# Transformer blocks with attention, RWKV mixing, gating and routed experts

A Trainium2 kernel in Tile, and a series of changes to it. Each change is traced through the code, then its result is given.

The kernel carves most of its SBUF tiles out of two large arena tiles, `arena` and `arena_r`, and streams weights through rings of raw and split pieces. `split_act` writes an fp32 operand as a high part on ScalarE and a remainder on VectorE, and `mm3` adds three TensorE products of those parts into a PSUM tile. PSUM tiles come from two pools, `ps` and `pc`, with four banks each. In `second_mixer` the `attention` and `gate` methods are generators: a loop over `attention` steps it and draws one step of the chained `gate` generators each time, and a second loop drains the rest. Tile orders writers and readers by the accesses of the instructions that the Python code issues, and it gives a PSUM tile its slot at its first write.

## The inputs

The reference program's inputs, by name, type and shape:

~~~text
x: float32 [1, 256, 1024]
norm_mix: float32 [2, 1024]
norm_ffn: float32 [2, 1024]
norm_final: float32 [1024]
a_w_in: float32 [1, 1024, 4096]
a_v_gain: float32 [1, 2048]
a_w_s: float32 [1, 8, 128, 128]
a_b_s: float32 [1, 8, 128]
a_w_out: float32 [1, 2048, 1024]
b_w_in: float32 [1, 1024, 3072]
b_conv_w: float32 [1, 4, 1536]
b_conv_b: float32 [1, 1536]
b_w_a: float32 [1, 6, 256, 256]
b_b_a: float32 [1, 6, 256]
b_w_x: float32 [1, 6, 256, 256]
b_b_x: float32 [1, 6, 256]
b_lambda: float32 [1, 1536]
b_w_out: float32 [1, 1536, 1024]
f_w_up: float32 [2, 1024, 6144]
f_conv_w: float32 [2, 3, 6144]
f_conv_b: float32 [2, 6144]
f_w_down: float32 [2, 3072, 1024]
c_2: float32 [1, 1024]
ada_w_2: float32 [1, 1024, 6144]
ada_b_2: float32 [1, 6144]
mix_norm_g_2: float32 [1, 1024]
w_in_2: float32 [1, 1024, 4936]
kv_norm_g_2: float32 [1, 256]
w_kv_up_2: float32 [1, 256, 1024]
q_norm_g_2: float32 [1, 64]
k_norm_g_2: float32 [1, 64]
rwkv_mu_2: float32 [1, 1824]
rwkv_w0_2: float32 [1, 512]
rwkv_w2_2: float32 [1, 64, 512]
rwkv_a0_2: float32 [1, 512]
rwkv_a2_2: float32 [1, 64, 512]
rwkv_g2_2: float32 [1, 160, 512]
rwkv_k_k_2: float32 [1, 512]
rwkv_k_a_2: float32 [1, 512]
rwkv_r_k_2: float32 [1, 8, 64]
rwkv_ln_w_2: float32 [1, 512]
rwkv_ln_b_2: float32 [1, 512]
w_branch_attn_2: float32 [1, 512, 1024]
w_branch_rwkv_2: float32 [1, 512, 1024]
w_out_2: float32 [1, 1024, 1024]
moe_norm_g_2: float32 [1, 1024]
router_group_w_2: float32 [1, 1024, 4]
router_expert_w_2: float32 [1, 1024, 32]
router_expert_bias_2: float32 [1, 32]
expert_w_gate_2: float32 [1, 32, 1024, 512]
expert_w_up_2: float32 [1, 32, 1024, 512]
expert_w_down_2: float32 [1, 32, 512, 1024]
~~~

## The kernel

This version passes the check below. Parts that the changes do not touch are left out, as marked.

~~~python
import math
from contextlib import ExitStack, contextmanager
from itertools import chain
import concourse.bass as bass
import concourse.tile as tile
from concourse import mybir
F32 = mybir.dt.float32
F32R = mybir.dt.float32r
I32 = mybir.dt.int32
AF = mybir.ActivationFunctionType
ALU = mybir.AluOpType
AX = mybir.AxisListType
PSUM = bass.MemoryType.PSUM
S = 256
D = 1024
NT = 2
TT = (slice(0, 128), slice(128, 256))
HS = (slice(0, 64), slice(64, 128))
class Arena:
    SMALL = 1000
    def __init__(self, t, a=0, n=None):
        self.t, self.now = t, 0
        self.gaps = [(a, a + (n or t.shape[1]), 0)]
    def take(self, n):
        n = -(-n // 8) * 8
        fits = []
        for i, (a, _, _) in enumerate(self.gaps):
            end, when, j = a, 0, i
            while j < len(self.gaps) and self.gaps[j][0] <= end and end < a + n:
# ... lines 30 to 48 left out
    def __init__(self, net, af=None):
        self.net, self.tags, self.af = net, {}, af or net.af
    def tile(self, shape, dtype=F32, name="", bufs=1):
        words = math.prod(shape[1:])
        arena = self.net.ar if dtype == F32R else self.af
        rec = self.tags.setdefault(name, [arena, [], 0])
        if len(rec[1]) < bufs:
            rec[1].append((arena.take(words), words))
        a, n = rec[1][rec[2] % bufs]
        assert n == words
        rec[2] += 1
        return view(arena.t[:shape[0], a:a + words], shape[1:], dtype)
    def drop(self, *names):
        for name in names:
            arena, slots, _ = self.tags.pop(name)
            for a, n in slots:
                arena.give(a, n)
# ... lines 66 to 73 left out
def flat(t):
    n = len(t.shape) - 1
    names = " ".join("abcde"[:n])
    return t.rearrange(f"p {names} -> p ({names})") if n > 1 else t
class Net:
    F_WORDS, R_WORDS = 31872, 16384
    def __init__(self, nc, tc, ctx, A, out, taps=None):
        self.nc, self.tc, self.A, self.out, self.taps = nc, tc, A, out, taps or {}
        E = ctx.enter_context
        self.const = E(tc.tile_pool(name="const", bufs=1))
        self.small = E(tc.tile_pool(name="small", bufs=2))
        self.ps = E(tc.tile_pool(name="ps", bufs=4, space=PSUM))
        self.pc = E(tc.tile_pool(name="pc", bufs=4, space=PSUM))
        self.dram = E(tc.tile_pool(name="dram", bufs=1, space=bass.MemoryType.DRAM))
        self.af = Arena(E(tc.tile_pool(name="f32", bufs=1)).tile([128, self.F_WORDS], F32, name="arena"))
        self.rstack = E(ExitStack())
        self.ar = Arena(self.rstack.enter_context(tc.tile_pool(name="f32r", bufs=1)).tile(
            [128, self.R_WORDS], F32R, name="arena_r"))
        self.uid = 0
        self.base = Scope(self)
        self.places = {"raw": [[], 0], "split": [[], 0]}
        self.x = [self.base.tile([128, D], name=f"x{t}") for t in range(NT)]
        self.hT = tuple(self.base.tile([128, 8, S], F32R, name=n) for n in ("hT_h", "hT_l"))
        self.setup()
    def nm(self, s):
        self.uid += 1
        return f"{s}_{self.uid}"
    def psum(self):
        return self.ps.tile([128, 512], F32, tag="ps", name=self.nm("ps"))
    def bank(self):
        return self.pc.tile([128, 512], F32, tag="pc", name=self.nm("pc"))
    @contextmanager
    def scope(self, af=None):
        s = Scope(self, af)
        yield s
        s.drop(*list(s.tags))
    def part(self, p, n, name):
        p.tile([128, n], name=name)
        return Arena(self.af.t, p.tags[name][1][0][0], n)
    def stile(self, n, tag, dtype=F32, bufs=2):
        return self.small.tile([128, n], dtype, tag=tag, name=self.nm(tag), bufs=bufs)
# ... lines 115 to 120 left out
    def tapT(self, name, parts):
        if name in self.taps:
            for i, z in enumerate(parts):
                self.nc.sync.dma_start(self.taps[name][i].rearrange("(a p) t -> p a t", p=128), z.bitcast(F32))
    def setup(self):
        nc, c = self.nc, self.const
        it = c.tile([128, 128], I32, name="it")
        nc.gpsimd.iota(it, pattern=[[1, 128]], base=0, channel_multiplier=-1)
        self.ident = c.tile([128, 128], F32, name="ident")
        nc.vector.tensor_scalar(self.ident, it, 0.0, None, op0=ALU.is_equal)
        self.tril = c.tile([128, 128], F32, name="tril")
        nc.vector.tensor_scalar(self.tril, it, 0.0, None, op0=ALU.is_le)
    def columns(self, name, parts):
        nc = self.nc
        total = sum(p.shape[0] for p in parts)
        dst = self.const.tile([128, total], F32, name=name)
# ... lines 137 to 155 left out
    def pk_col(self, ap, name):
        t = self.const.tile([128, ap.shape[0] // 128], F32, name=name)
# ... lines 158 to 163 left out
    PIECE = 1024
    def ring(self, raw, split):
        for kind, n in (("raw", raw), ("split", split)):
            slots = self.places[kind][0]
            arena, words = (self.af, self.PIECE) if kind == "raw" else (self.ar, 2 * self.PIECE)
            while len(slots) > n:
                arena.give(slots.pop(0), words)
            while len(slots) < n:
                slots.append(arena.take(words))
# ... lines 173 to 176 left out
    def load_raw(self, src):
# ... lines 178 to 181 left out
        return v
    def wload(self, src):
        a, b = src.shape[1], src.shape[2]
        step = self.PIECE // b
        assert -(-a // step) <= len(self.places["split"][0])
        out = []
        for a0 in range(0, a, step):
            m = min(step, a - a0)
            raw = self.load_raw(src[:, a0:a0 + m])
            o = self.place("split")
            parts = [view(self.ar.t[:, o + i * self.PIECE:o + i * self.PIECE + m * b], (m, b), F32R) for i in range(2)]
            self.split_act(parts[0], parts[1], raw)
            out += [(parts[0][:, i], parts[1][:, i]) for i in range(m)]
        return out
    def w_in(self, w, c0, n):
        return w.rearrange("(p k) n -> p k n", p=128)[:, :, c0:c0 + n]
    def w_rows(self, w, k0, nk, c0, n):
        return w[k0 * 128:(k0 + nk) * 128, c0:c0 + n].rearrange("(a p) b -> p a b", p=128)
    def mm3(self, acc, a, b, first, last):
        nc = self.nc
        (ah, al), (bh, bl) = a, b
        kw = dict(skip_group_check=True)
        nc.tensor.matmul(acc, ah, bh, start=first, stop=False, **kw)
        nc.tensor.matmul(acc, ah, bl, start=False, stop=False, **kw)
        nc.tensor.matmul(acc, al, bh, start=False, stop=last, **kw)
    def tok(self, xT, k, t):
        return tuple(z[:, k, TT[t]] for z in xT)
    def blk(self, xT, k):
        return tuple(z[:, k] for z in xT)
    def col(self, w, j, n=128):
        return tuple(z[:, j * 128:j * 128 + n] for z in w)
    def feats(self, banks, src, xT, widths=None):
        widths = widths or [128] * (src.shape[2] // 128)
        last = src.shape[1] - 1
        for k, wk in enumerate(self.wload(src)):
            for j, n in enumerate(widths):
                o = banks[j // 2][:n, (j % 2) * S:(j % 2 + 1) * S]
                self.mm3(o, self.col(wk, j, n), self.blk(xT, k), k == 0 and j % 2 == 0, k == last)
    def split_act(self, hi, lo, src):
        self.nc.scalar.activation(hi, src, AF.Copy)
        self.nc.vector.tensor_tensor(lo, src, hi.bitcast(F32), ALU.subtract)
# ... lines 223 to 244 left out
    def squares(self, x):
        with self.scope() as p:
            return [[self.sums(x[t], n, p.tile([128, 512], name="junk", bufs=2)) for n in range(2)] for t in range(NT)]
    def norm_T(self, x, ss, gcol, shcol=None):
        nc = self.nc
        hi, lo = self.hT
        with self.scope() as p:
            banks = [self.psum().rearrange("p (a b) -> p a b", b=S) for _ in range(4)]
            for t in range(NT):
                r = self.rms(ss[t])
                xs = p.tile([128, D], name="xs", bufs=2)
                for n in range(2):
                    nc.vector.tensor_scalar(xs[:, n * 512:(n + 1) * 512], x[t][:, n * 512:(n + 1) * 512], r, None, op0=ALU.mult)
                for k in range(8):
                    nc.tensor.transpose(banks[k // 2][:, k % 2, TT[t]], xs[:, k::8], self.ident)
            for k in range(8):
                ps, g = banks[k // 2][:, k % 2], gcol[:, k:k + 1]
                if shcol is None:
                    nc.scalar.activation(hi[:, k], ps, AF.Copy, scale=g)
                    nc.vector.scalar_tensor_tensor(lo[:, k], ps, g, hi[:, k].bitcast(F32), op0=ALU.mult, op1=ALU.subtract)
                else:
                    s = shcol[:, k:k + 1]
                    full = p.tile([128, S], name="full", bufs=2)
                    nc.vector.tensor_scalar(full, ps, g, s, op0=ALU.mult, op1=ALU.add)
                    self.split_act(hi[:, k], lo[:, k], full)
        return hi, lo
    def transpose_split(self, src, nb, hi, lo, t):
        nc = self.nc
        for b0 in range(0, nb, 4):
# ... lines 274 to 278 left out
            self.split_act(hi[sl], lo[sl], ps[:, :m])
    def out_proj(self, acc, items, first, last):
        order = [(t, i) for t in range(NT) for i in items] if last else [(t, i) for i in items for t in range(NT)]
        for t, it in order:
            yk, wk = it
            for n in range(2):
                self.mm3(acc[t][n], yk(t), tuple(z[:, n * 512:(n + 1) * 512] for z in wk),
                         first and it is items[0], last and it is items[-1])
    def items(self, yT, w, k0, nk):
        ws = self.wload(self.w_rows(w, k0, nk, 0, D))
        return [((lambda t, k=k: self.tok(yT, k, t)), ws[k]) for k in range(nk)]
    def banks(self):
        return [[self.bank() for _ in range(2)] for _ in range(NT)]
    def residual(self, acc, gate=None):
        tt = self.nc.vector.tensor_tensor
        ss = []
        with self.scope() as p:
            for t in range(NT):
                ss.append([])
                for n in range(2):
                    sl = slice(n * 512, (n + 1) * 512)
                    src = acc[t][n]
                    if gate is not None:
                        src = p.tile([128, 512], name="gated", bufs=2)
                        tt(src, acc[t][n], gate[:, sl], ALU.mult)
                    tt(self.x[t][:, sl], self.x[t][:, sl], src, ALU.add)
                    ss[t].append(self.sums(self.x[t], n, p.tile([128, 512], name="junk", bufs=2)))
        return ss
    def mixer_a(self, hT):
        nc, A = self.nc, self.A
        w_in, w_out = A["a_w_in"][0], A["a_w_out"][0]
        with self.scope() as p:
            gain = self.bcast_row(A["a_v_gain"][0], p.tile([128, 2048], name="vgain"))
            bs = self.columns("a_bs", [A["a_b_s"][0]])
            ws = p.tile([128, 8, 128], name="ws")
            nc.scalar.dma_start(ws, A["a_w_s"][0].rearrange("g t s -> t g s"))
            wsT = p.tile([128, 8, 128], name="wsT")
            v = [p.tile([128, 2048], name=f"v{t}") for t in range(NT)]
            ssv = [p.tile([128, 4], name=f"ssv{t}") for t in range(NT)]
# ... lines 318 to 323 left out
            for n in range(4):
                for t, acc in enumerate(z_chunk(2048 + 512 * n)):
                    dst = v[t][:, n * 512:(n + 1) * 512]
                    nc.scalar.activation(dst, acc, AF.Gelu_apprx_tanh)
                    nc.scalar.activation(p.tile([128, 512], name="junk"), dst, AF.Square, accum_out=ssv[t][:, n:n + 1])
# ... lines 329 to 342 left out
            def mix(m, uu):
                y = tuple(p.tile([128, 4, S], F32R, name=s, bufs=2) for s in ("yh", "yl"))
                for t in range(NT):
                    pm = self.psum()
                    for j in range(2):
                        g = 2 * m + j
                        nc.tensor.matmul(pm[:, j * 256:(j + 1) * 256], wsT[:, g], v[t][:, g * 256:(g + 1) * 256],
                                         start=True, stop=True)
                    for j in range(2):
                        sl = slice(j * 256, (j + 1) * 256)
                        nc.vector.scalar_tensor_tensor(uu[t][:, sl], pm[:, sl], bs[:, 2 * m + j:2 * m + j + 1],
                                                       uu[t][:, sl], op0=ALU.add, op1=ALU.mult)
                    self.transpose_split(uu[t], 4, y[0], y[1], t)
                return y
            u, y, acc_o = {}, {}, None
            for n in range(6):
                if n < 4:
                    u[n] = []
                    for acc in z_chunk(512 * n):
                        ut = p.tile([128, 512], name="u", bufs=4)
# ... lines 363 to 377 left out
    def ffn(self, hT, layer, side):
# ... lines 379 to 382 left out
        with self.scope() as p:
            acc, hd = None, {}
            for s in range(13):
                if s < 12:
                    gv = [p.tile([128, 2, S], name=n, bufs=2) for n in ("gate", "val")]
# ... lines 388 to 393 left out
                    hd[s] = tuple(p.tile([128, 2, S], F32R, name=n, bufs=2) for n in ("hh", "hl"))
# ... lines 395 to 405 left out
    def mixer_b(self, hT, side):
# ... lines 407 to 412 left out
        with self.scope() as p:
            T = lambda n, bufs=1: p.tile([128, 4, S], name=n, bufs=bufs)
            R = lambda n: (lambda z: (z[:, 0], z[:, 1]))(p.tile([128, 2, 4, S], F32R, name=n))
# ... lines 416 to 463 left out
    def lru_setup(self):
# ... lines 465 to 480 left out
        c4, c2, ha, hx = (c.tile([128, 12], F32, name=n) for n in ("c4", "c2", "hba", "hbx"))
# ... lines 482 to 486 left out
    def first_block(self):
# ... lines 488 to 503 left out
        with self.scope() as self.mod_scope:
# ... lines 505 to 519 left out
            with self.scope() as p:
                g = self.bcast_row(A["norm_final"], p.tile([128, D], name="g_final"))
# ... lines 522 to 525 left out
    MOD_ORDER = (2, 3, 0, 1, 4, 5, 8, 9, 6, 7, 10, 11)
    def mod_setup(self):
# ... lines 528 to 532 left out
        self.c_b = c.tile([128, 8, 32], F32, name="c_b")
# ... lines 534 to 537 left out
        self.sel4 = c.tile([128, 1], F32, name="sel4")
        nc.vector.tensor_scalar(self.sel4, ip, 0.0, None, op0=ALU.is_equal)
        self.mod = self.dram.tile([1, 6 * D], F32, name="mod")
        self.mod_todo, self.mod_ready = list(self.MOD_ORDER), []
        self.ada_b = c.tile([12, 512], F32, name="ada_b")
        nc.scalar.dma_start(self.ada_b, A["ada_b_2"].rearrange("o (n f) -> (o n) f", n=12))
    def mod_load(self):
# ... lines 545 to 547 left out
        for half in range(2):
            t = self.mod_scope.tile([128, 4, 512], name="ada", bufs=5)
# ... lines 550 to 556 left out
    def mod_steps(self, n, psum=None):
        nc, psum = self.nc, psum or self.bank
        for _ in range(n):
# ... lines 560 to 568 left out
            part = self.mod_scope.tile([128, 512], name="mpart", bufs=2)
            nc.scalar.copy(part, ps)
            row = self.mod_scope.tile([1, 512], name="mrow", bufs=2)
# ... lines 572 to 576 left out
    def mod_vec(self, i):
        return self.mod[0, i * D:(i + 1) * D]
    def mod_cols(self, shift, scale, gain, name):
        sc, sh, g = self.pk_col(self.mod_vec(scale), f"{name}_sc"), self.pk_col(self.mod_vec(shift), f"{name}_sh"), \
            self.pk_col(gain, f"{name}_g")
        self.nc.vector.scalar_tensor_tensor(g, sc, 1.0, g, op0=ALU.add, op1=ALU.mult)
        return g, sh
    UNIT = 4160
    def setup2(self):
        nc, A, c = self.nc, self.A, self.const
        self.a_img = self.dram.tile([32, self.UNIT], F32, name="a_img")
        self.x_img = [self.dram.tile([32, self.UNIT], F32, name=f"x_img{i}") for i in range(2)]
        with self.scope() as p:
            z = p.tile([128, self.UNIT // 4], name="zero")
# ... lines 591 to 598 left out
        self.rd = c.tile([128, 27], F32, name="rd")
# ... lines 600 to 604 left out
        self.qkg = c.tile([128, 2], F32, name="qkg")
        for i, n in enumerate(("q_norm_g_2", "k_norm_g_2")):
            for h in range(2):
                nc.scalar.dma_start(self.qkg[HS[h], i:i + 1], A[n].rearrange("o d -> d o"))
        nc.vector.tensor_scalar(self.qkg[:, 0:1], self.qkg[:, 0:1], 0.125, None, op0=ALU.mult)
        self.kvg = self.pk_col(A["kv_norm_g_2"][0], "kvg")
    def setup_rwkv(self):
# ... lines 612 to 624 left out
        self.m_pair = c.tile([128, 2, 64], F32, name="m_pair")
        ts(self.m_pair[:, 0], d, fr, hi[:, 2:3], op0=ALU.is_gt, op1=ALU.mult)
        ts(self.m_pair[:, 1], d, fr, None, op0=ALU.is_ge)
        self.m_off = c.tile([128, 64], F32, name="m_off")
# ... lines 629 to 631 left out
        self.cmask = c.tile([128, S], F32, name="cmask")
        nc.vector.memset(self.cmask, 1.0)
        nc.vector.memset(self.cmask[:, 0:S:64], 0.0)
        self.hones = c.tile([128, 128], F32, name="hones")
        for h in range(2):
            ts(self.hones[:, HS[h]], d, 0.0, hi[:, h:h + 1], op0=ALU.mult, op1=ALU.add)
        self.hsel = c.tile([128, 4, 8], F32, name="hsel")
# ... lines 639 to 641 left out
        self.hexp = c.tile([8, 4, 128], F32, name="hexp")
# ... lines 643 to 646 left out
    def mix(self, dst, ps, m, n=128):
        nc = self.nc
        nc.scalar.activation(dst, ps, AF.Copy, scale=self.rd[:n, m:m + 1])
        nc.vector.scalar_tensor_tensor(dst[:, 1:], ps[:, :S - 1], self.rc[:n, m:m + 1], dst[:, 1:],
                                       op0=ALU.mult, op1=ALU.add)
    def w2(self, c0, n):
        return self.w_in(self.A["w_in_2"][0], c0, n)
    def rwkv_low(self, sg, a, g, q):
        nc, A = self.nc, self.A
        with self.scope(q) as q:
            lw, la, lg, lt = (q.tile([128, 512], name=n) for n in ("lw", "la", "lg", "lt"))
            for t in (lw, la, lt):
                nc.gpsimd.memset(t, 0.0)
            nc.scalar.dma_start(lw[:64], A["rwkv_w2_2"][0])
            nc.scalar.dma_start(la[64:], A["rwkv_a2_2"][0])
            nc.scalar.dma_start(lg, A["rwkv_g2_2"][0, :128])
            nc.scalar.dma_start(lt[:32], A["rwkv_g2_2"][0, 128:])
            xwa, xg, xt = (q.tile([128, S], name=n) for n in ("xwa", "xg", "xt"))
            nc.gpsimd.memset(xt, 0.0)
            ps, ps2 = self.psum(), self.psum()
            self.feats([ps, ps2], self.w2(2600, 288), self.hT, [128, 128, 32])
            self.mix(xwa, ps[:, :S], 12)
            self.mix(xg, ps[:, S:], 13)
            self.mix(xt[:32], ps2[:32, :S], 14, 32)
            nc.scalar.activation(xwa[:64], xwa[:64], AF.Tanh)
            for t in (xg, xt[:32]):
                nc.scalar.activation(t, t, AF.Tanh, scale=0.5)
                nc.scalar.activation(t, t, AF.Copy, scale=0.5, bias=0.5)
            for i, (t, l) in enumerate(((sg, lw), (a, la), (g, None))):
                for half in range(2):
                    ps = self.bank()
                    for j in range(2):
                        b = 2 * half + j
                        o, cs = ps[:, j * S:(j + 1) * S], slice(b * 128, (b + 1) * 128)
                        if l is not None:
                            nc.tensor.matmul(o, l[:, cs], xwa, start=True, stop=True)
                            nc.scalar.activation(t[:, b], o, AF.Tanh, scale=0.5, bias=self.rd[:, 15 + 4 * i + b:16 + 4 * i + b])
                        else:
                            nc.tensor.matmul(o, lg[:, cs], xg, start=True, stop=False)
                            nc.tensor.matmul(o, lt[:, cs], xt, start=False, stop=True)
                    if l is None:
                        nc.scalar.copy(flat(t[:, 2 * half:2 * half + 2]), ps)
            for t in (sg, a):
                nc.scalar.activation(t, t, AF.Copy, scale=0.5, bias=0.5)
    def rwkv_proj(self, t, i):
        banks = [self.psum(), self.psum()]
        self.feats(banks, self.w2(1064 + 512 * i, 512), self.hT)
        for b in range(4):
            self.mix(t[:, b], banks[b // 2][:, (b % 2) * S:(b % 2 + 1) * S], 4 * i + b)
    def rwkv_prep(self, p, z, KR, KB, bon, k, v, sg, a):
        nc = self.nc
# ... lines 698 to 700 left out
        tt, ts = nc.vector.tensor_tensor, nc.vector.tensor_scalar
        kk, r = KR[:, 0], KR[:, 1]
        tmp = z.tile([128, 4, S], name="rw_tmp")
        cum = sg
        for b in range(4):
            nc.vector.tensor_tensor_scan(cum[:, b], self.cmask, sg[:, b], 0.0, ALU.mult, ALU.add)
        mid, e0 = z.tile([128, 16], name="rw_mid"), z.tile([128, 16], name="rw_e0")
        end = p.tile([128, 16], name="rw_end")
# ... lines 709 to 715 left out
        for b in range(4):
            nc.scalar.activation(tmp[:, b], k[:, b], AF.Square, scale=rc[:, 23 + b:24 + b])
            nc.scalar.activation(kk[:, b], k[:, b], AF.Copy, scale=rc[:, 23 + b:24 + b])
        ps = self.bank()
        for t in range(NT):
            for b in range(4):
                nc.tensor.matmul(ps[:, 8 * t:8 * t + 8], tmp[:, b, TT[t]], self.hsel[:, b], start=b == 0, stop=b == 3)
        ss, rt, nt = (z.tile([128, 16], name=f"rw_{n}") for n in ("ss", "rt", "nt"))
        ts(ss, ps[:, :16], 1e-24, None, op0=ALU.max)
        self.newton(rt, ss, nt)
        rn = z.tile([8, S], name="rw_rn")
        ps = self.bank()
        for t in range(NT):
            nc.tensor.transpose(ps[:8, TT[t]], rt[:, 8 * t:8 * t + 8], self.ident)
        nc.vector.tensor_copy(rn, ps[:8, :S])
        for b in range(4):
            nc.scalar.activation(tmp[:, b], a[:, b], AF.Identity, scale=rc[:, 27 + b:28 + b], bias=rd[:, 23 + b:24 + b])
        tt(k, k, tmp, ALU.mult)
        for h in range(2):
            sl = slice(2 * h, 2 * h + 2)
            pn = self.bank()
            for j in range(2):
                nc.tensor.matmul(pn[:, j * S:(j + 1) * S], self.hexp[:8, 2 * h + j], rn, start=True, stop=True)
# ... lines 739 to 751 left out
    def rwkv_bonus(self, bon, v):
        nc = self.nc
        for h in range(2):
            ps, sl = self.psum(), slice(2 * h, 2 * h + 2)
            for j in range(2):
                nc.tensor.matmul(ps[:, j * S:(j + 1) * S], self.hones, bon[:, 2 * h + j], start=True, stop=True)
            nc.vector.tensor_tensor(flat(bon[:, sl]), flat(v[:, sl]), ps, ALU.mult)
    def rwkv_pairs(self, p, KR, KB):
        nc = self.nc
        tt = nc.vector.tensor_tensor
        LO, HI = HS
        q128 = lambda t: t.rearrange("p (a b) -> p a b", b=128)
        kb = lambda rows, b, c: flat(KB[rows, 4 * b + c])
        A1 = p.tile([128, 4, 2, 4, 64], name="A1")
        A3 = p.tile([128, 4, 2, 4, 64], name="A3")
        LH = p.tile([128, 4, 2, 4, 128], name="LH")
        low = [flat(t)[:64] for t in (A1, A3)]
        pr, Qs = low[0][:, :1024].rearrange("p (a b) -> p a b", b=32), low[0][:, 1024:].rearrange("p (i a b) -> p i a b", i=2, b=64)
        N, T = (low[1][:, 1024 * i:1024 * i + 1024].rearrange("p (a b) -> p a b", b=32) for i in range(2))
        Fs = low[1][:, :1024].rearrange("p (i a b) -> p i a b", i=2, b=64)
        bc4 = lambda m, n: m[:, None].to_broadcast([64, 4, n])
        for c in range(4):
            for h in range(2):
                ps = q128(self.bank())
                for b in range(4):
                    nc.tensor.matmul(ps[:, b], kb(HS[h], b, c), KR[HS[h], :, b, 64 * c:64 * c + 64], start=True, stop=True)
                tt(A1[HI, c, h], ps[HI, :, :64], bc4(self.m_pair[HI, 0], 64), ALU.mult)
                tt(A3[HI, c, h], ps[HI, :, 64:], bc4(self.m_pair[HI, 1], 64), ALU.mult)
# ... lines 780 to 795 left out
        KN = p.tile([128, 4, 4, 128], name="KN")
# ... lines 797 to 804 left out
    def rwkv_chain(self, p, ops, v, fe, done):
        nc = self.nc
        tt = nc.vector.tensor_tensor
        LO, HI = HS
        LH, A1, A3, KN, Qs, Fs = ops
        q64 = lambda t: t.rearrange("p (a b) -> p a b", b=64)
        FE = p.tile([128, 4, 4, 2], name="FE")
        for h in range(2):
            nc.vector.tensor_copy(FE[HI, :, :, h], fe[HS[h]].rearrange("p b c -> p c b"))
        XX = [p.tile([128, 8, 64], name=f"XX{c}") for c in range(4)]
        VU, VS = ([p.tile([128, 8, 64], name=f"{n}{i}") for i in range(2)] for n in ("VU", "VS"))
        Y = [XX[2 * i].rearrange("p (b h) v -> p b h v", h=2) for i in range(2)]
# ... lines 817 to 830 left out
        for c in range(4):
            L = u8(A1[HI, c])
# ... lines 833 to 836 left out
            Q = Qs[:, c % 2]
# ... lines 838 to 843 left out
        for c in range(4):
# ... lines 845 to 851 left out
            F = Fs[:, c % 2]
# ... lines 853 to 876 left out
    def rwkv_out(self, i, Y, sq, bon, g, out):
        nc = self.nc
        tt, stt = nc.vector.tensor_tensor, nc.vector.scalar_tensor_tensor
        Y8 = Y.rearrange("p b h v -> p (b h) v")
        m = self.stile(8, "gn_m")
        b8 = lambda z: z[:, :, None].to_broadcast([128, 8, 64])
        nc.vector.tensor_reduce(m, Y8, AX.X, ALU.add)
        nc.vector.tensor_scalar(m, m, 1.0 / 64, None, op0=ALU.mult)
        tt(Y8, Y8, b8(m), ALU.subtract)
        nc.scalar.activation(sq, Y8, AF.Square)
        nc.vector.tensor_reduce(m, sq, AX.X, ALU.add)
        tt(Y8, Y8, b8(self.rsqrt(m, 1.0 / 64, 64e-5, 8)), ALU.mult)
        ps = self.bank().rearrange("p (a b) -> p a b", b=128)
        for b in range(4):
            nc.tensor.transpose(ps[:, b], Y[:, b].rearrange("p h v -> p (h v)"), self.ident)
            o = bon[:, b, TT[i]]
            stt(o, ps[:, b], self.rc[:, 35 + b:36 + b], o, op0=ALU.mult, op1=ALU.add)
            stt(o, o, self.rc[:, 39 + b:40 + b], g[:, b, TT[i]], op0=ALU.add, op1=ALU.mult)
        self.split_act(out[0][:, :, TT[i]], out[1][:, :, TT[i]], bon[:, :, TT[i]])
    def index_in(self, p):
        nc = self.nc
        qi, ki, wiT = p.tile([128, 2, S], name="qi"), p.tile([128, S], name="ki"), p.tile([40, S], name="wiT")
        pk, pq = self.psum(), self.psum()
        self.feats([pq, pk], self.w2(768, 296), self.hT, [128, 128, 40])
        for h in range(4):
            nc.scalar.copy(ki[32 * h:32 * h + 32], pk[:32, :S])
        nc.scalar.copy(wiT[32:40], pk[32:40, :S])
        nc.scalar.copy(flat(qi), pq)
        return qi, ki, wiT
    def index_mask(self, p, qi, ki, wiT, bias):
        nc = self.nc
        tt, ts, stt = nc.vector.tensor_tensor, nc.vector.tensor_scalar, nc.vector.scalar_tensor_tensor
        BIG = 1e33
        keys = (slice(0, 128), slice(128, 384))
        di = p.tile([128, 384], I32, name="di")
        cneg = p.tile([128, 384], name="cneg")
        for t in range(NT):
            nc.gpsimd.iota(di[:, keys[t]], pattern=[[1, 128 * (t + 1)]], base=-128 * t, channel_multiplier=-1)
        nc.vector.tensor_copy(bias, di)
        ts(cneg, bias, 0.0, -BIG, op0=ALU.is_gt, op1=ALU.mult)
        tt(bias, bias, cneg, ALU.add)
        for t in range(NT):
            n = 128 * (t + 1)
# ... lines 920 to 926 left out
            acc = p.tile([128, S], name="iacc", bufs=2)[:, :n]
            for h in range(8):
# ... lines 929 to 931 left out
                rl = p.tile([128, S], name="irl", bufs=2)[:, :n]
# ... lines 933 to 943 left out
            ts(acc, acc, -3e38, 1.0, op0=ALU.is_equal, op1=ALU.subtract)
            stt(bias[:, keys[t]], acc, BIG, bias[:, keys[t]], op0=ALU.mult, op1=ALU.add)
            yield
    def qkv(self, p):
        nc, A = self.nc, self.A
        tt = nc.vector.tensor_tensor
        qT, kT = (p.tile([128, 4, S], name=n) for n in ("qT", "kT"))
        vn = p.tile([128, NT, 512], name="vn")
        with self.scope() as s:
            def head_T(ps, t, i, dst):
                x = s.tile([128, 8, 64], name="hn", bufs=2)
                v = ps.rearrange("p (h d) -> p h d", d=64)
                nc.scalar.activation(x, v, AF.Square)
                ss = self.stile(8, "hss")
                nc.vector.tensor_reduce(ss, x, AX.X, ALU.add)
                r = self.rsqrt(ss, 1.0 / 64, 1e-6, 8)
                tt(x, v, r[:, :, None].to_broadcast([128, 8, 64]), ALU.mult)
                ps = self.psum().rearrange("p (a b) -> p a b", b=128)
                for b in range(4):
                    nc.tensor.transpose(ps[:, b], flat(x)[:, b * 128:(b + 1) * 128], self.ident)
                nc.scalar.activation(dst[:, :, TT[t]], ps, AF.Copy, scale=self.qkg[:, i:i + 1])
            pq = [self.psum() for _ in range(NT)]
            for k, w in enumerate(self.wload(self.w2(0, 512))):
                for t in range(NT):
                    self.mm3(pq[t], self.tok(self.hT, k, t), w, k == 0, k == 7)
            for t in range(NT):
                head_T(pq[t], t, 0, qT)
            kvh, kvl = (s.tile([128, 2, S], F32R, name=n) for n in ("kvh", "kvl"))
            pk = [self.psum() for _ in range(NT)]
            for k, w in enumerate(self.wload(self.w2(512, 256))):
                for t in range(NT):
                    self.mm3(pk[t][:, :256], self.tok(self.hT, k, t), w, k == 0, k == 7)
            pt = self.psum().rearrange("p (a b) -> p a b", b=S)
            for t in range(NT):
                x = s.tile([128, 256], name="kvx", bufs=2)
# ... lines 979 to 984 left out
            for b in range(2):
                g = self.kvg[:, b:b + 1]
                nc.scalar.activation(kvh[:, b], pt[:, b], AF.Copy, scale=g)
                nc.vector.scalar_tensor_tensor(kvl[:, b], pt[:, b], g, kvh[:, b].bitcast(F32), op0=ALU.mult, op1=ALU.subtract)
            acc = self.banks()
            for k, w in enumerate(self.wload(self.w_in(A["w_kv_up_2"][0], 0, D))):
                for t in range(NT):
                    for n in range(2):
                        self.mm3(acc[t][n], self.tok((kvh, kvl), k, t), tuple(z[:, n * 512:(n + 1) * 512] for z in w),
                                 k == 0, k == 1)
            for t in range(NT):
                head_T(acc[t][0], t, 1, kT)
                nc.scalar.copy(vn[:, t], acc[t][1])
        return qT, kT, vn
    def attention(self, p, qT, kT, vn, bias, out):
        nc = self.nc
        stt = nc.vector.scalar_tensor_tensor
        keys = (slice(0, 128), slice(128, 384))
        for b in range(4):
            po = self.psum()
            for h in range(2):
                hd, hs = 2 * b + h, HS[h]
                pl = self.psum()
                for t in range(NT):
                    nc.tensor.matmul(pl[:, keys[t]], qT[hs, b, TT[t]], kT[hs, b, :128 * (t + 1)], start=True, stop=True)
                z = p.tile([128, 384], name="logits", bufs=2)
                stt(z, bias, 2.0 ** -(hd + 1), pl[:, :384], op0=ALU.mult, op1=ALU.add)
                mx, sm = self.stile(2, "mx"), self.stile(2, "sm")
                for t in range(NT):
                    nc.vector.tensor_reduce(mx[:, t:t + 1], z[:, keys[t]], AX.X, ALU.max)
                nc.vector.tensor_scalar(mx, mx, -1.0, None, op0=ALU.mult)
                for t in range(NT):
                    nc.scalar.activation(z[:, keys[t]], z[:, keys[t]], AF.Exp, bias=mx[:, t:t + 1], accum_out=sm[:, t:t + 1])
                nc.vector.reciprocal(sm, sm)
                for t in range(NT):
                    nc.scalar.activation(z[:, keys[t]], z[:, keys[t]], AF.Copy, scale=sm[:, t:t + 1])
                pt = self.psum()
                for s in range(3):
                    nc.tensor.transpose(pt[:, s * 128:(s + 1) * 128], z[:, s * 128:(s + 1) * 128], self.ident)
                pT = p.tile([128, 3, 128], name="pT", bufs=2)
                nc.scalar.copy(flat(pT), pt[:, :384])
                vh = slice(hd * 64, hd * 64 + 64)
                kw = dict(skip_group_check=True)
                nc.tensor.matmul(po[hs, :128], vn[:, 0, vh], pT[:, 0], start=True, stop=True, **kw)
                nc.tensor.matmul(po[hs, 128:S], vn[:, 0, vh], pT[:, 1], start=True, stop=False, **kw)
                nc.tensor.matmul(po[hs, 128:S], vn[:, 1, vh], pT[:, 2], start=False, stop=True, **kw)
                if h == 0:
                    yield
            self.split_act(out[0][:, b], out[1][:, b], po[:, :S])
            yield
    def second_norm(self):
        g1, sh1 = self.mod_cols(0, 1, self.A["mix_norm_g_2"][0], "mix")
        self.norm_T(self.x, self.squares(self.x), g1, sh1)
    def gate(self, gate, i):
        for f in range(0, 8, 2):
            ps = self.psum()
            self.feats([ps], self.w2(2888 + 1024 * i + 128 * f, 256), self.hT)
            self.nc.scalar.activation(flat(gate[:, f:f + 2]), ps, AF.Tanh, scale=0.5)
            yield
    def branch(self, w, o, gate):
        ws = self.wload(self.w_rows(w, 0, 4, 0, D))
        for j in range(4):
            ps = self.psum()
            for k in range(4):
                for i in range(2):
                    self.mm3(ps[:, i * S:(i + 1) * S], self.col(ws[k], 2 * j + i), self.blk(o, k), k == 0 and i == 0, k == 3)
            g = flat(gate[:, 2 * j:2 * j + 2])
            self.nc.vector.scalar_tensor_tensor(g, g, 1.0, ps, op0=ALU.add, op1=ALU.mult)
            yield 2 * j
    def second_mixer(self):
        nc, tc, A, x = self.nc, self.tc, self.A, self.x
        tt, stt = nc.vector.tensor_tensor, nc.vector.scalar_tensor_tensor
        self.ring(0, 4)
        park = self.dram.tile([S, D], F32, name="x_park")
        for t in range(NT):
            nc.sync.dma_start(park[TT[t]], x[t])
        self.base.drop("x0", "x1")
        with ExitStack() as es:
            E = lambda: es.enter_context(self.scope())
            p, z, pa, pg, pc = E(), E(), E(), E(), E()
            split = lambda n: (lambda y: (y[:, 0], y[:, 1]))(p.tile([128, 2, 4, S], F32R, name=n))
            oa = split("oa")
            gates = [pg.tile([128, 8, S], name=f"gate{i}") for i in range(2)]
            room = self.part(p, 10240, "room")
            first, second = Arena(self.af.t, room.gaps[0][0], 7168), Arena(self.af.t, room.gaps[0][0] + 7168, 3072)
            both = z.tile([128, 4096], name="rw_KRB")
            self.ring(4, 4)
            KR, KB = view(both[:, :2048], (2, 4, S), F32), view(both[:, 2048:], (16, 2, 64), F32)
            v, g, bon = (z.tile([128, 4, S], name=f"rw_{n}") for n in ("v", "g", "bon"))
            bias = pa.tile([128, 384], name="bias")
            with self.scope(first) as zz, self.scope(second) as px:
                sg, k, a = (zz.tile([128, 4, S], name=f"rw_{n}") for n in ("sg", "k", "a"))
                self.rwkv_low(sg, a, g, first)
                mask = self.index_mask(px, *self.index_in(px), bias)
                self.rwkv_proj(k, 1)
                next(mask)
                self.rwkv_proj(KR[:, 1], 0)
                next(mask)
                self.rwkv_proj(v, 2)
                fe = self.rwkv_prep(p, zz, KR, KB, bon, k, v, sg, a)
            qT, kT, vn = self.qkv(pa)
            with self.scope(room) as pr:
                ops = self.rwkv_pairs(pr, KR, KB)
                z.drop("rw_KRB")
                orw = split("orw")
                self.rwkv_bonus(bon, v)
                self.rwkv_chain(pc, ops, v, fe, lambda i, Y, junk: self.rwkv_out(i, Y, junk, bon, g, orw))
                fill = chain(self.gate(gates[0], 0), self.gate(gates[1], 1))
                for _ in self.attention(pa, qT, kT, vn, bias, oa):
                    next(fill, None)
                for _ in fill:
                    pass
                self.tapT("oa", oa)
                pa.drop(*list(pa.tags))
                for _ in self.branch(A["w_branch_attn_2"][0], oa, gates[0]):
                    pass
            self.tapT("orw", orw)
            pc.drop(*list(pc.tags))
            z.drop("rw_g", "rw_v", "rw_bon")
            p.drop("room", "oa")
            self.ring(8, 5)
            self.x = x = [self.base.tile([128, D], name=f"x{t}") for t in range(NT)]
            for t in range(NT):
                nc.sync.dma_start(x[t], park[TT[t]])
            gt1 = self.bcast_row(self.mod_vec(2), p.tile([128, D], name="gt1"))
            m = self.hT
            for j in self.branch(A["w_branch_rwkv_2"][0], orw, gates[1]):
                sl = slice(j, j + 2)
                ga, gr = (flat(y[:, sl]) for y in gates)
                tt(ga, ga, gr, ALU.add)
                mh, ml = (flat(y[:, sl]) for y in m)
                nc.scalar.activation(mh, ga, AF.Copy, scale=0.5)
                stt(ml, ga, 0.5, mh.bitcast(F32), op0=ALU.mult, op1=ALU.subtract)
            self.tapT("merged", m)
            acc = self.banks()
            for i in range(2):
                mi = tuple(y[:, 4 * i:4 * i + 4] for y in m)
                self.out_proj(acc, self.items(mi, A["w_out_2"][0], 4 * i, 4), i == 0, i == 1)
            return self.residual(acc, gt1)
    CAP = 32
    WPIECE = 2048
    def router_setup(self):
        nc, A, c = self.nc, self.A, self.const
        self.rw = c.tile([128, 8, 36], F32, name="rw")
        nc.scalar.dma_start(self.rw[:, :, :4], A["router_group_w_2"][0].rearrange("(p k) b -> p k b", p=128))
        nc.scalar.dma_start(self.rw[:, :, 4:], A["router_expert_w_2"][0].rearrange("(p k) b -> p k b", p=128))
        self.rb = c.tile([128, 32], F32, name="rb")
# ... lines 1132 to 1134 left out
        self.iota32 = c.tile([128, 32], F32, name="iota32")
        nc.vector.tensor_copy(self.iota32, it)
        self.down8 = c.tile([128, 8], F32, name="down8")
        nc.vector.tensor_scalar(self.down8, self.iota32[:, :8], -1.0, 8.0, op0=ALU.mult, op1=ALU.add)
        self.before = c.tile([128, 128], F32, name="before")
        nc.vector.tensor_scalar(self.before, self.tril, -1.0, 1.0, op0=ALU.mult, op1=ALU.add)
        self.ones = c.tile([128, 128], F32, name="ones")
        nc.vector.memset(self.ones, 1.0)
    def route(self, p, xT):
        nc = self.nc
        tt, ts, stt = nc.vector.tensor_tensor, nc.vector.tensor_scalar, nc.vector.scalar_tensor_tensor
        T = lambda n, w: p.tile([128, 2, w], name=f"rt_{n}")
# ... lines 1147 to 1154 left out
        def first_max(v, n, s):
# ... lines 1156 to 1161 left out
            return m, oh
        mg, pg, sg = T("mg", 1), T("pg", 4), T("sg", 1)
        nc.vector.tensor_reduce(mg, lg, AX.X, ALU.max)
        tt(pg, lg, bc(mg, 4), ALU.subtract)
        nc.scalar.activation(pg, pg, AF.Exp)
        nc.vector.tensor_reduce(sg, pg, AX.X, ALU.add)
        nc.vector.reciprocal(sg, sg)
        tt(pg, pg, bc(sg, 4), ALU.mult)
        pm, ohg = first_max(pg, 4, "g")
        sel, ein = T("sel", 32), T("ein", 8)
        g48 = lambda z, t: z[:, t].rearrange("p (g e) -> p g e", g=4)
# ... lines 1173 to 1191 left out
        M, W = T("M", 32), T("W", 32)
# ... lines 1193 to 1196 left out
    def moe(self, ss):
# ... lines 1198 to 1202 left out
        gt2 = self.bcast_row(self.mod_vec(5), p.tile([128, D], name="gt2"))
        xn = [p.tile([128, D], name=f"xn{t}") for t in range(NT)]
        xT = p.tile([128, 8, S], name="xT")
        banks = [self.psum().rearrange("p (a b) -> p a b", b=S) for _ in range(4)]
        for t in range(NT):
            r = self.rms(ss[t])
# ... lines 1209 to 1211 left out
            for k in range(8):
                nc.tensor.transpose(banks[k // 2][:, k % 2, TT[t]], xn[t][:, k::8], self.ident)
        for k in range(8):
            src, g, s = banks[k // 2][:, k % 2], self.g2[:, k:k + 1], self.sh2[:, k:k + 1]
            if k % 2:
                nc.scalar.activation(xT[:, k], src, AF.Identity, scale=g, bias=s)
            else:
                ts(xT[:, k], src, g, s, op0=ALU.mult, op1=ALU.add)
        M, W = self.route(p, xT)
# ... lines 1221 to 1223 left out
        pos = p.tile([128, 2, 32], name="pos")
# ... lines 1225 to 1242 left out
    def finish_blocks(self):
        self.ring(0, 0)
        self.rstack.close()
        room = self.tc.tile_pool(name="experts", bufs=1)
        more = self.rstack.enter_context(room).tile([128, self.R_WORDS], F32, name="arena_w")
        self.wplaces = [(more, i * self.WPIECE) for i in range(self.R_WORDS // self.WPIECE)]
        self.wplaces = [(self.af.t, self.af.take(self.WPIECE)) for _ in range(6)] + self.wplaces
        self.wnext = 0
# ... lines 1251 to 1256 left out
    def expert_pass(self, p, xn, pos, W, gt2):
        nc, A, x = self.nc, self.A, self.x
        tt = nc.vector.tensor_tensor
        CAP = self.CAP
        wg, wu, wd = A["expert_w_gate_2"][0], A["expert_w_up_2"][0], A["expert_w_down_2"][0]
        iota = self.iota32[:, None, :CAP].to_broadcast([128, 4, CAP])
        for G in range(8):
            es4 = slice(4 * G, 4 * G + 4)
            so, sw = (p.tile([128, 2, 4, CAP], name=n, bufs=2) for n in ("so", "sw"))
# ... lines 1266 to 1269 left out
            xg = p.tile([128, 8, 128], name="xg", bufs=2)
            for b0 in (0, 4):
# ... lines 1272 to 1275 left out
                for j in range(4):
                    k = b0 + j
                    nc.scalar.activation(xg[:, k], ps[:, j], AF.Identity, scale=self.g2[:, k:k + 1], bias=self.sh2[:, k:k + 1])
            st = p.tile([128, S], name="st", bufs=2)
            ps = self.psum()
            for t in range(NT):
                nc.tensor.transpose(ps[:, TT[t]], flat(sw[:, t]), self.ident)
            nc.scalar.copy(st, ps[:, :S])
            gu = [self.bank(), self.bank()]
            for half in range(2):
                for i, w in enumerate((wg, wu)):
                    ws = [self.load_w(w[4 * G + e].rearrange("(p k) f -> p k f", k=8)[:, 4 * half:4 * half + 4])
                          for e in range(4)]
                    for k in range(4):
                        kk = 4 * half + k
                        for e in range(4):
                            es = slice(32 * e, 32 * e + 32)
                            nc.tensor.matmul(gu[i][es], xg[:, kk, es], ws[e][:, k], start=kk == 0, stop=kk == 7,
                                             skip_group_check=True)
            hd = p.tile([128, 512], name="hd", bufs=2)
            nc.scalar.activation(hd, gu[0], AF.Silu)
            tt(hd, hd, gu[1], ALU.mult)
            hT = p.tile([128, 4, 128], name="heT", bufs=2)
# ... lines 1299 to 1301 left out
            nc.vector.tensor_copy(hT, ps)
            yo = [self.bank(), self.bank()]
            for half in range(2):
                ws = [self.load_w(wd[4 * G + e].rearrange("(p k) f -> p k f", k=4)[:, 2 * half:2 * half + 2])
                      for e in range(4)]
                for k in range(2):
                    kk = 2 * half + k
                    for n in range(2):
                        for e in range(4):
                            es = slice(32 * e, 32 * e + 32)
                            nc.tensor.matmul(yo[n][es], hT[:, kk, es], ws[e][:, k, n * 512:(n + 1) * 512],
                                             start=kk == 0, stop=kk == 3, skip_group_check=True)
            ys = p.tile([128, 2, 512], name="ys", bufs=2)
# ... lines 1315 to 1323 left out
def build(nc, tc, A, out, taps=None, start=None):
    with ExitStack() as ctx:
        net = Net(nc, tc, ctx, A, out, taps)
        if start is None:
# ... lines 1328 to 1343 left out
def kernel(**inputs):
# ... lines 1345 to 1349 left out
    for name, value in inputs.items():
        a = np.ascontiguousarray(value)
        arrays[name] = a
        A[name] = nc.dram_tensor(name, a.shape, mybir.dt.from_np(a.dtype), kind="ExternalInput").ap()
    out = nc.dram_tensor("out", (1, S, D), F32, kind="ExternalOutput").ap()
# ... lines 1355 to 1359 left out
~~~

## The check

Each version is built for the chip and then run in the instruction-level simulator with its race detector on. The run must end, and the outputs must be finite and agree with the reference within bounds. A version can fail by a data race (a PSUM bank conflict among them), a semaphore race, a deadlock, NaN or inf, wrong values, a read of memory that it has not written, or a refusal by the build. The simulator fills memory that was never written with NaN and refuses most reads of bytes that still belong to an earlier tile. Tile gives a tile its slot at its first write; tiles of one tag take their slots in the order in which the code first writes them, while other ready work may be reordered; a deadlock over slots is found when the kernel is built.

## Change 1, to the kernel above

~~~diff
--- before.py
+++ after.py
@@ -1,6 +1,5 @@
 import math
 from contextlib import ExitStack, contextmanager
-from itertools import chain
 import concourse.bass as bass
 import concourse.tile as tile
 from concourse import mybir
@@ -80,16 +79,16 @@
     def __init__(self, nc, tc, ctx, A, out, taps=None):
         self.nc, self.tc, self.A, self.out, self.taps = nc, tc, A, out, taps or {}
         E = ctx.enter_context
+        self.uid = 0
         self.const = E(tc.tile_pool(name="const", bufs=1))
         self.small = E(tc.tile_pool(name="small", bufs=2))
-        self.ps = E(tc.tile_pool(name="ps", bufs=4, space=PSUM))
-        self.pc = E(tc.tile_pool(name="pc", bufs=4, space=PSUM))
+        self.pstack = E(ExitStack())
+        self.open_psum(ps=4, pc=4)
         self.dram = E(tc.tile_pool(name="dram", bufs=1, space=bass.MemoryType.DRAM))
         self.af = Arena(E(tc.tile_pool(name="f32", bufs=1)).tile([128, self.F_WORDS], F32, name="arena"))
         self.rstack = E(ExitStack())
         self.ar = Arena(self.rstack.enter_context(tc.tile_pool(name="f32r", bufs=1)).tile(
             [128, self.R_WORDS], F32R, name="arena_r"))
-        self.uid = 0
         self.base = Scope(self)
         self.places = {"raw": [[], 0], "split": [[], 0]}
         self.x = [self.base.tile([128, D], name=f"x{t}") for t in range(NT)]
@@ -98,10 +97,14 @@
     def nm(self, s):
         self.uid += 1
         return f"{s}_{self.uid}"
-    def psum(self):
-        return self.ps.tile([128, 512], F32, tag="ps", name=self.nm("ps"))
+    def open_psum(self, **banks):
+        self.pstack.close()
+        self.pools = {n: self.pstack.enter_context(self.tc.tile_pool(name=self.nm(n), bufs=k, space=PSUM))
+                      for n, k in banks.items()}
+    def psum(self, pool="ps"):
+        return self.pools[pool].tile([128, 512], F32, tag=pool, name=self.nm(pool))
     def bank(self):
-        return self.pc.tile([128, 512], F32, tag="pc", name=self.nm("pc"))
+        return self.psum("pc")
     @contextmanager
     def scope(self, af=None):
         s = Scope(self, af)
@@ -688,8 +691,8 @@
                         nc.scalar.copy(flat(t[:, 2 * half:2 * half + 2]), ps)
             for t in (sg, a):
                 nc.scalar.activation(t, t, AF.Copy, scale=0.5, bias=0.5)
-    def rwkv_proj(self, t, i):
-        banks = [self.psum(), self.psum()]
+    def rwkv_proj(self, t, i, pool):
+        banks = [self.psum(pool), self.psum(pool)]
         self.feats(banks, self.w2(1064 + 512 * i, 512), self.hT)
         for b in range(4):
             self.mix(t[:, b], banks[b // 2][:, (b % 2) * S:(b % 2 + 1) * S], 4 * i + b)
@@ -986,15 +989,14 @@
                 g = self.kvg[:, b:b + 1]
                 nc.scalar.activation(kvh[:, b], pt[:, b], AF.Copy, scale=g)
                 nc.vector.scalar_tensor_tensor(kvl[:, b], pt[:, b], g, kvh[:, b].bitcast(F32), op0=ALU.mult, op1=ALU.subtract)
-            acc = self.banks()
-            for k, w in enumerate(self.wload(self.w_in(A["w_kv_up_2"][0], 0, D))):
-                for t in range(NT):
+            ws = self.wload(self.w_in(A["w_kv_up_2"][0], 0, D))
+            for t in range(NT):
+                acc = [self.psum(), self.psum()]
+                for k, w in enumerate(ws):
                     for n in range(2):
-                        self.mm3(acc[t][n], self.tok((kvh, kvl), k, t), tuple(z[:, n * 512:(n + 1) * 512] for z in w),
-                                 k == 0, k == 1)
-            for t in range(NT):
-                head_T(acc[t][0], t, 1, kT)
-                nc.scalar.copy(vn[:, t], acc[t][1])
+                        self.mm3(acc[n], self.tok((kvh, kvl), k, t), tuple(z[:, n * 512:(n + 1) * 512] for z in w), k == 0, k == 1)
+                head_T(acc[0], t, 1, kT)
+                nc.scalar.copy(vn[:, t], acc[1])
         return qT, kT, vn
     def attention(self, p, qT, kT, vn, bias, out):
         nc = self.nc
@@ -1044,7 +1046,7 @@
     def branch(self, w, o, gate):
         ws = self.wload(self.w_rows(w, 0, 4, 0, D))
         for j in range(4):
-            ps = self.psum()
+            ps = self.psum("pg")
             for k in range(4):
                 for i in range(2):
                     self.mm3(ps[:, i * S:(i + 1) * S], self.col(ws[k], 2 * j + i), self.blk(o, k), k == 0 and i == 0, k == 3)
@@ -1054,6 +1056,7 @@
     def second_mixer(self):
         nc, tc, A, x = self.nc, self.tc, self.A, self.x
         tt, stt = nc.vector.tensor_tensor, nc.vector.scalar_tensor_tensor
+        self.open_psum(ps=3, pc=3, pg=2)
         self.ring(0, 4)
         park = self.dram.tile([S, D], F32, name="x_park")
         for t in range(NT):
@@ -1076,11 +1079,11 @@
                 sg, k, a = (zz.tile([128, 4, S], name=f"rw_{n}") for n in ("sg", "k", "a"))
                 self.rwkv_low(sg, a, g, first)
                 mask = self.index_mask(px, *self.index_in(px), bias)
-                self.rwkv_proj(k, 1)
+                self.rwkv_proj(k, 1, "pg")
                 next(mask)
-                self.rwkv_proj(KR[:, 1], 0)
+                self.rwkv_proj(KR[:, 1], 0, "pg")
                 next(mask)
-                self.rwkv_proj(v, 2)
+                self.rwkv_proj(v, 2, "pg")
                 fe = self.rwkv_prep(p, zz, KR, KB, bon, k, v, sg, a)
             qT, kT, vn = self.qkv(pa)
             with self.scope(room) as pr:
@@ -1089,11 +1092,9 @@
                 orw = split("orw")
                 self.rwkv_bonus(bon, v)
                 self.rwkv_chain(pc, ops, v, fe, lambda i, Y, junk: self.rwkv_out(i, Y, junk, bon, g, orw))
-                fill = chain(self.gate(gates[0], 0), self.gate(gates[1], 1))
-                for _ in self.attention(pa, qT, kT, vn, bias, oa):
-                    next(fill, None)
-                for _ in fill:
-                    pass
+                self.attention(pa, qT, kT, vn, bias, oa)
+                for i in range(2):
+                    self.gate(gates[i], i)
                 self.tapT("oa", oa)
                 pa.drop(*list(pa.tags))
                 for _ in self.branch(A["w_branch_attn_2"][0], oa, gates[0]):
@@ -1116,7 +1117,7 @@
                 nc.scalar.activation(mh, ga, AF.Copy, scale=0.5)
                 stt(ml, ga, 0.5, mh.bitcast(F32), op0=ALU.mult, op1=ALU.subtract)
             self.tapT("merged", m)
-            acc = self.banks()
+            acc = [[self.bank(), self.bank()], [self.bank(), self.psum()]]
             for i in range(2):
                 mi = tuple(y[:, 4 * i:4 * i + 4] for y in m)
                 self.out_proj(acc, self.items(mi, A["w_out_2"][0], 4 * i, 4), i == 0, i == 1)
@@ -1243,6 +1244,7 @@
     def finish_blocks(self):
         self.ring(0, 0)
         self.rstack.close()
+        self.open_psum(ps=4, pc=4)
         room = self.tc.tile_pool(name="experts", bufs=1)
         more = self.rstack.enter_context(room).tile([128, self.R_WORDS], F32, name="arena_w")
         self.wplaces = [(more, i * self.WPIECE) for i in range(self.R_WORDS // self.WPIECE)]
~~~

This change reopens PSUM as pools `ps`, `pc` and `pg`, moves several tiles between them, regroups the last matmuls of `qkv` per token tile, and calls `attention` and `gate` as plain statements. Two things are to be checked: whether the two `acc` tiles and `head_T`'s tile fit the three `ps` slots, and whether those calls write `oa` and `gates` before `branch` reads them.

`acc = [self.psum(), self.psum()]` draws two `ps` tiles per token tile and `head_T` draws one, which makes three for `ps=3`. `acc[0]` is last read by `tt(x, v, ...)` in `head_T`, and `acc[1]` by `nc.scalar.copy(vn[:, t], acc[1])`. Both reads stand ahead of the next token tile's first matmul and need none of its tiles. The slots suffice.

`attention` still contains `if h == 0:` with a `yield`, and another `yield` after `split_act`; `gate` still ends its loop body with `yield`. A call of such a Python function only builds a generator, and the diff deletes the loops that stepped them. `self.attention(pa, qT, kT, vn, bias, oa)` and `self.gate(gates[i], i)` therefore issue no instruction.

`branch` first multiplies `self.blk(o, k)`, taken from the unfilled `oa`, and its `scalar_tensor_tensor` then reads the unfilled `g`. Both are views into whole-arena tiles, so the reads return whatever those words hold, and that enters the merged result and `x`.

Verdict: it gives wrong values.

Result: the version gave wrong values.

~~~text
output 0 (1, 256, 1024): relative error 1.303e+00 (under 2e-2 is asked for); farthest at (0, 39, 16): 173.74269104003906 for -751.1634521484375
~~~

## Change 2, to the kernel above

This one passes the check and is taken as given; a later change starts from it.

~~~diff
--- before.py
+++ after.py
@@ -1,6 +1,5 @@
 import math
 from contextlib import ExitStack, contextmanager
-from itertools import chain
 import concourse.bass as bass
 import concourse.tile as tile
 from concourse import mybir
@@ -80,16 +79,16 @@
     def __init__(self, nc, tc, ctx, A, out, taps=None):
         self.nc, self.tc, self.A, self.out, self.taps = nc, tc, A, out, taps or {}
         E = ctx.enter_context
+        self.uid = 0
         self.const = E(tc.tile_pool(name="const", bufs=1))
         self.small = E(tc.tile_pool(name="small", bufs=2))
-        self.ps = E(tc.tile_pool(name="ps", bufs=4, space=PSUM))
-        self.pc = E(tc.tile_pool(name="pc", bufs=4, space=PSUM))
+        self.pstack = E(ExitStack())
+        self.open_psum(ps=4, pc=4)
         self.dram = E(tc.tile_pool(name="dram", bufs=1, space=bass.MemoryType.DRAM))
         self.af = Arena(E(tc.tile_pool(name="f32", bufs=1)).tile([128, self.F_WORDS], F32, name="arena"))
         self.rstack = E(ExitStack())
         self.ar = Arena(self.rstack.enter_context(tc.tile_pool(name="f32r", bufs=1)).tile(
             [128, self.R_WORDS], F32R, name="arena_r"))
-        self.uid = 0
         self.base = Scope(self)
         self.places = {"raw": [[], 0], "split": [[], 0]}
         self.x = [self.base.tile([128, D], name=f"x{t}") for t in range(NT)]
@@ -98,10 +97,14 @@
     def nm(self, s):
         self.uid += 1
         return f"{s}_{self.uid}"
-    def psum(self):
-        return self.ps.tile([128, 512], F32, tag="ps", name=self.nm("ps"))
+    def open_psum(self, **banks):
+        self.pstack.close()
+        self.pools = {n: self.pstack.enter_context(self.tc.tile_pool(name=self.nm(n), bufs=k, space=PSUM))
+                      for n, k in banks.items()}
+    def psum(self, pool="ps"):
+        return self.pools[pool].tile([128, 512], F32, tag=pool, name=self.nm(pool))
     def bank(self):
-        return self.pc.tile([128, 512], F32, tag="pc", name=self.nm("pc"))
+        return self.psum("pc")
     @contextmanager
     def scope(self, af=None):
         s = Scope(self, af)
@@ -688,8 +691,8 @@
                         nc.scalar.copy(flat(t[:, 2 * half:2 * half + 2]), ps)
             for t in (sg, a):
                 nc.scalar.activation(t, t, AF.Copy, scale=0.5, bias=0.5)
-    def rwkv_proj(self, t, i):
-        banks = [self.psum(), self.psum()]
+    def rwkv_proj(self, t, i, pool):
+        banks = [self.psum(pool), self.psum(pool)]
         self.feats(banks, self.w2(1064 + 512 * i, 512), self.hT)
         for b in range(4):
             self.mix(t[:, b], banks[b // 2][:, (b % 2) * S:(b % 2 + 1) * S], 4 * i + b)
@@ -1028,23 +1031,19 @@
                 nc.tensor.matmul(po[hs, :128], vn[:, 0, vh], pT[:, 0], start=True, stop=True, **kw)
                 nc.tensor.matmul(po[hs, 128:S], vn[:, 0, vh], pT[:, 1], start=True, stop=False, **kw)
                 nc.tensor.matmul(po[hs, 128:S], vn[:, 1, vh], pT[:, 2], start=False, stop=True, **kw)
-                if h == 0:
-                    yield
             self.split_act(out[0][:, b], out[1][:, b], po[:, :S])
-            yield
     def second_norm(self):
         g1, sh1 = self.mod_cols(0, 1, self.A["mix_norm_g_2"][0], "mix")
         self.norm_T(self.x, self.squares(self.x), g1, sh1)
     def gate(self, gate, i):
         for f in range(0, 8, 2):
-            ps = self.psum()
+            ps = self.psum("pg")
             self.feats([ps], self.w2(2888 + 1024 * i + 128 * f, 256), self.hT)
             self.nc.scalar.activation(flat(gate[:, f:f + 2]), ps, AF.Tanh, scale=0.5)
-            yield
     def branch(self, w, o, gate):
         ws = self.wload(self.w_rows(w, 0, 4, 0, D))
         for j in range(4):
-            ps = self.psum()
+            ps = self.psum("pg")
             for k in range(4):
                 for i in range(2):
                     self.mm3(ps[:, i * S:(i + 1) * S], self.col(ws[k], 2 * j + i), self.blk(o, k), k == 0 and i == 0, k == 3)
@@ -1054,6 +1053,7 @@
     def second_mixer(self):
         nc, tc, A, x = self.nc, self.tc, self.A, self.x
         tt, stt = nc.vector.tensor_tensor, nc.vector.scalar_tensor_tensor
+        self.open_psum(ps=3, pc=3, pg=2)
         self.ring(0, 4)
         park = self.dram.tile([S, D], F32, name="x_park")
         for t in range(NT):
@@ -1076,11 +1076,11 @@
                 sg, k, a = (zz.tile([128, 4, S], name=f"rw_{n}") for n in ("sg", "k", "a"))
                 self.rwkv_low(sg, a, g, first)
                 mask = self.index_mask(px, *self.index_in(px), bias)
-                self.rwkv_proj(k, 1)
+                self.rwkv_proj(k, 1, "pg")
                 next(mask)
-                self.rwkv_proj(KR[:, 1], 0)
+                self.rwkv_proj(KR[:, 1], 0, "pg")
                 next(mask)
-                self.rwkv_proj(v, 2)
+                self.rwkv_proj(v, 2, "pg")
                 fe = self.rwkv_prep(p, zz, KR, KB, bon, k, v, sg, a)
             qT, kT, vn = self.qkv(pa)
             with self.scope(room) as pr:
@@ -1089,11 +1089,9 @@
                 orw = split("orw")
                 self.rwkv_bonus(bon, v)
                 self.rwkv_chain(pc, ops, v, fe, lambda i, Y, junk: self.rwkv_out(i, Y, junk, bon, g, orw))
-                fill = chain(self.gate(gates[0], 0), self.gate(gates[1], 1))
-                for _ in self.attention(pa, qT, kT, vn, bias, oa):
-                    next(fill, None)
-                for _ in fill:
-                    pass
+                self.attention(pa, qT, kT, vn, bias, oa)
+                for i in range(2):
+                    self.gate(gates[i], i)
                 self.tapT("oa", oa)
                 pa.drop(*list(pa.tags))
                 for _ in self.branch(A["w_branch_attn_2"][0], oa, gates[0]):
@@ -1116,7 +1114,7 @@
                 nc.scalar.activation(mh, ga, AF.Copy, scale=0.5)
                 stt(ml, ga, 0.5, mh.bitcast(F32), op0=ALU.mult, op1=ALU.subtract)
             self.tapT("merged", m)
-            acc = self.banks()
+            acc = [[self.bank(), self.bank()], [self.bank(), self.psum()]]
             for i in range(2):
                 mi = tuple(y[:, 4 * i:4 * i + 4] for y in m)
                 self.out_proj(acc, self.items(mi, A["w_out_2"][0], 4 * i, 4), i == 0, i == 1)
@@ -1243,6 +1241,7 @@
     def finish_blocks(self):
         self.ring(0, 0)
         self.rstack.close()
+        self.open_psum(ps=4, pc=4)
         room = self.tc.tile_pool(name="experts", bufs=1)
         more = self.rstack.enter_context(room).tile([128, self.R_WORDS], F32, name="arena_w")
         self.wplaces = [(more, i * self.WPIECE) for i in range(self.R_WORDS // self.WPIECE)]
~~~

## Change 3, on top of change 2

~~~diff
--- before.py
+++ after.py
@@ -989,15 +989,14 @@
                 g = self.kvg[:, b:b + 1]
                 nc.scalar.activation(kvh[:, b], pt[:, b], AF.Copy, scale=g)
                 nc.vector.scalar_tensor_tensor(kvl[:, b], pt[:, b], g, kvh[:, b].bitcast(F32), op0=ALU.mult, op1=ALU.subtract)
-            acc = self.banks()
-            for k, w in enumerate(self.wload(self.w_in(A["w_kv_up_2"][0], 0, D))):
-                for t in range(NT):
+            ws = self.wload(self.w_in(A["w_kv_up_2"][0], 0, D))
+            for t in range(NT):
+                acc = [self.psum(), self.psum()]
+                for k, w in enumerate(ws):
                     for n in range(2):
-                        self.mm3(acc[t][n], self.tok((kvh, kvl), k, t), tuple(z[:, n * 512:(n + 1) * 512] for z in w),
-                                 k == 0, k == 1)
-            for t in range(NT):
-                head_T(acc[t][0], t, 1, kT)
-                nc.scalar.copy(vn[:, t], acc[t][1])
+                        self.mm3(acc[n], self.tok((kvh, kvl), k, t), tuple(z[:, n * 512:(n + 1) * 512] for z in w), k == 0, k == 1)
+                head_T(acc[0], t, 1, kT)
+                nc.scalar.copy(vn[:, t], acc[1])
         return qT, kT, vn
     def attention(self, p, qT, kT, vn, bias, out):
         nc = self.nc
~~~

This change makes `qkv` run its key-value up-projection one token tile at a time, with two accumulators from `self.psum()` in place of `self.banks()`. Two things are to be checked: whether the two `acc` tiles and the tile that `head_T` takes fit the three slots of `ps`, and whether the split pieces in `ws` stay intact until the second token tile has read them.

Within one token tile the `ps` first writes come in the order `acc[0]`, `acc[1]`, then the transposes into the tile of `head_T`: three tiles for three slots. `acc[0]` is last read by `tt(x, v, ...)`, `head_T`'s tile by the `activation` into `dst`, and `acc[1]` by `nc.scalar.copy(vn[:, t], acc[1])`. Each reader precedes the second token tile in the code and uses nothing that tile produces. All three slots come free, so the second round can take them.

The source of `ws` has two blocks of 1024 columns, matching the two blocks of `kvh`. `step = self.PIECE // b` is 1, so `wload` makes two pieces, and its assert compares 2 with the four split slots of `self.ring(4, 4)`. Both pieces can stand at once. The `wload` calls in `gate` and `branch` come later in the code, and Tile makes an overwrite wait for earlier readers. Each `acc[n]` gets `k == 0` as its start and `k == 1` as its end, so its sum is complete.

Verdict: it passes the check.

Result: the version passed the check.

## Change 4, on top of change 3

~~~diff
--- before.py
+++ after.py
@@ -1030,7 +1030,10 @@
                 nc.tensor.matmul(po[hs, :128], vn[:, 0, vh], pT[:, 0], start=True, stop=True, **kw)
                 nc.tensor.matmul(po[hs, 128:S], vn[:, 0, vh], pT[:, 1], start=True, stop=False, **kw)
                 nc.tensor.matmul(po[hs, 128:S], vn[:, 1, vh], pT[:, 2], start=False, stop=True, **kw)
+                if h == 0:
+                    yield
             self.split_act(out[0][:, b], out[1][:, b], po[:, :S])
+            yield
     def second_norm(self):
         g1, sh1 = self.mod_cols(0, 1, self.A["mix_norm_g_2"][0], "mix")
         self.norm_T(self.x, self.squares(self.x), g1, sh1)
~~~

This change adds two `yield` statements to `attention`, one after the first head of each pair and one after each `split_act`. Two things are to be checked: whether the statement `self.attention(pa, qT, kT, vn, bias, oa)` executes the body so that `oa` is written before `branch` reads it, and whether `po` keeps its `ps` slot from the first head to `split_act`.

`second_mixer` calls `self.attention(pa, qT, kT, vn, bias, oa)` as a bare statement, with no `for` and no `next` around it. With a `yield` in its body, `attention` becomes a generator function, so that call builds a generator object, drops it and executes no line of the body. No matmul, `Exp` or `split_act(out[0][:, b], ...)` is issued, and `oa` receives nothing. `gate` holds no `yield`, so its calls do run and fill `gates`.

`po` is drawn inside that same body, and so is its last reader, the `split_act`. Since the body is not entered, `po` takes no slot; the added lines cause no slot shortage and no deadlock.

`branch(A["w_branch_attn_2"][0], oa, gates[0])` then feeds `self.blk(o, k)` to `mm3`. `oa` is a view of the single tile `arena_r`, and Tile has no attention write to order the read after, so the products use whatever those words hold. They multiply into `gates[0]`, and `tt(ga, ga, gr, ALU.add)` carries the wrong attention branch into the output.

Verdict: it gives wrong values.

Result: the version gave wrong values.

~~~text
output 0 (1, 256, 1024): relative error 6.839e-01 (under 2e-2 is asked for); farthest at (0, 145, 16): 597.5262451171875 for -272.1033935546875
~~~
